# A change to a kernel

A Trainium2 kernel in raw Bass. Each change is traced through the code before it is run; then its result is given, and at the end why.

## The inputs

From the reference program:

~~~python
D_MODEL = 1024
BATCH = 1
SEQ = 256
DEPTH = 2
GRID_W = 64
CTX_LEN = 256
N_MIXERS = 4
Q_BLOCK = 128
ROPE_BASE = 10000.0
EPS = 1e-6
ADA_CHUNKS = 6
RET_HEADS = 4
RET_DK = D_MODEL // RET_HEADS
RET_DV = 2 * RET_DK
RET_CHUNK = 128
DIFF_HEADS = 8
DIFF_DH = D_MODEL // (2 * DIFF_HEADS)
DIFF_DV = 2 * DIFF_DH
NA_HEADS = 16
NA_DH = D_MODEL // NA_HEADS
NA_WIN_H = 8
NA_WIN_W = 16
MLA_HEADS = 16
MLA_Q_RANK = 256
MLA_KV_RANK = 128
MLA_NOPE = 64
MLA_ROPE = 32
MLA_V = 64
MLA_QK = MLA_NOPE + MLA_ROPE
FFN_HIDDEN = -(-8 * D_MODEL // (3 * 256)) * 256
N_MIXERS_2 = 2
D_FF = 4 * D_MODEL
CONV_WIDTH = 31
CONV_DIM = D_MODEL
MLSTM_INNER = 2 * D_MODEL
MLSTM_HEADS = 4
MLSTM_HEAD_DIM = MLSTM_INNER // MLSTM_HEADS
QKV_CONV_WIDTH = 5
CHUNK = 128
N_A = (DEPTH + 1) // 2
N_B = DEPTH // 2
ALPHA = (2 * DEPTH) ** 0.25
BETA = (8 * DEPTH) ** -0.25
LN_EPS = 1e-5
_drawn_inputs = setup_inputs
def setup_inputs(seed=0):
    out = dict(first_inputs(seed))
    for name, value in second_inputs(seed + 1).items():
        if name != "x":
            out[name + "_2"] = value
    return out
def setup_inputs(seed=0):
    import zlib
    import numpy as np
    out = dict(_drawn_inputs(seed))
    spreads = {}
    factors = {'ret_norm_g': 8.0,
     'diff_q_norm_g': 8.0,
     'diff_k_norm_g': 8.0,
     'diff_lambda': 8.0,
     'diff_subln_g': 24.052,
     'ada_b_2': 2.995,
     'conv_b_pw1_2': 8.0,
     'conv_b_dw_2': 8.0,
     'conv_ln_g_2': 35.719,
     'conv_ln_b_2': 41.824,
     'conv_b_pw2_2': 22.635,
     'ml_b_conv_2': 8.0,
     'ml_b_o_2': 26.115,
     'ml_gn_g_2': 28.546,
     'ml_skip_2': 28.586}
    for name, (base, spread) in spreads.items():
        noise = np.random.default_rng([zlib.crc32(name.encode()), seed]).standard_normal(out[name].shape)
        drawn = base * np.exp(spread * noise) if base else spread * noise
        out[name] = __import__('jax').numpy.asarray(drawn.astype(out[name].dtype))
    for name, factor in factors.items():
        out[name] = (out[name] * factor).astype(out[name].dtype)
    return out
~~~

## The kernel

This version passes the check below. Parts that the changes do not touch are left out, as marked.

~~~python
import math
from contextlib import ExitStack
import numpy as np
import concourse.bass as bass
from concourse import mybir
P = 128
D = 1024
LAT = 256
CTX = 256
TOK = LAT + CTX
DC = D // P
GRID_W = 64
RET_HEADS, RET_DK, RET_DV = 4, 256, 512
DIFF_HEADS, DIFF_DH, DIFF_DV = 8, 64, 128
FFN = 2816
FFN_C = FFN // P
MLP_HALF_C = 16
CONV_W, CONV_ROWS = 31, LAT // GRID_W
# ... lines 19 to 21 left out
CONV_OUT = CONV_IN - 2 * CONV_PAD
CONV_CTX = CONV_ROWS * ROW_PADDED
ML_INNER, ML_HEADS, ML_DH, ML_TAPS = 2048, 4, 512, 5
MLC = ML_INNER // P
ML_IN = LAT + CTX + 2 * (ML_TAPS - 1)
ML_OUT = ML_IN - (ML_TAPS - 1)
ML_CTX = LAT + ML_TAPS - 1
# ... lines 29 to 31 left out
ADA_TILES = 48
PHASES = [("ret_qk", 16), ("ret_v", 16), ("ret_g", 16), ("ret_out", 16), ("ffn0_in", 44), ("ffn0_out", 22),
          ("diff_qk", 16), ("diff_v", 8), ("diff_out", 8), ("ffn1_in", 44), ("ffn1_out", 22),
          ("pw1", 16), ("pw2", 8),
          ("mlp0a_in", 16), ("mlp0a_out", 16), ("mlp0b_in", 16), ("mlp0b_out", 16),
          ("up_x", 16), ("up_z", 16), ("ml_v", 32), ("ml_o", 64), ("ml_q", 32), ("ml_k", 32), ("down", 16),
          ("mlp1a_in", 16), ("mlp1a_out", 16), ("mlp1b_in", 16), ("mlp1b_out", 16)]
FIRST = {}
_n = 0
for _name, _count in PHASES:
    FIRST[_name] = _n
    _n += _count
N_TILES = _n
# ... lines 45 to 52 stand in the diff
_n = 0
for _name, _count in VEC_LAYOUT:
# ... lines 55 to 61 stand in the diff
    ACT = mybir.ActivationFunctionType
    ALU = mybir.AluOpType
    AX = mybir.AxisListType
    MUL, ADD, SUB, MAX, MIN = ALU.mult, ALU.add, ALU.subtract, ALU.max, ALU.min
    ctx = ExitStack()
    with ctx:
        base = (nc.sbuf_base + 31) // 32 * 32
        def at(name, shape, offset, dt=F32):
            return nc.alloc_sbuf_tensor_at(name, shape, dt, offset=base + offset)
        K = 1024
        RAW = at("w_raw", [P, SLOTS, 1024], 0)
# ... lines 73 to 75 left out
        H_AT, ARENA, TMP_AT, CONST_AT = 64 * K, 96 * K, 192 * K, 202 * K
        HHI = at("h_hi", [P, DC, TOK], H_AT, F32R)
        HLO = at("h_lo", [P, DC, TOK], H_AT + 16 * K, F32R)
        TMP = at("tmp", [P, 2560], TMP_AT)
        IDENT = at("ident", [P, P], CONST_AT)
        ONES = at("ones", [P, P], CONST_AT + 512)
# ... lines 82 to 87 stand in the diff
        ROPE = at("ret_rope", [P, 2, 2, LAT], ARENA + 64 * K)
        DECAY_E = at("ret_dist", [P, 6, 512], H_AT)
# ... lines 90 to 92 left out
        RSTAT = at("ret_stat", [P, 32], H_AT + 30 * K)
        LG = at("log_gamma", [P, 8], H_AT + 30 * K + 256)
        YHI = at("ret_y_hi", [P, 16, TOK], ARENA, F32R)
# ... lines 96 to 101 stand in the diff
        DO = at("diff_o", [P, 8, LAT], ARENA + 40 * K)
# ... lines 103 to 115 left out
        DCOL = at("diff_col", [P, 64], ARENA + 88 * K)
        CIN = at("conv_in", [P, 8, CONV_IN], ARENA)
        CACC = at("conv_acc", [P, 2, CONV_OUT], ARENA + 24 * K)
# ... lines 119 to 121 left out
        XMHI = at("xm_hi", [P, MLC, TOK], ARENA, F32R)
        XMLO = at("xm_lo", [P, MLC, TOK], ARENA + 32 * K, F32R)
# ... lines 124 to 126 left out
        MOG = at("ml_o_grp", [P, 2, 2, 1024], ARENA + 80 * K)
# ... lines 128 to 133 stand in the diff
        ROWS = at("ml_rows", [4, 16, 512], ARENA + 32 * K)
# ... lines 135 to 137 left out
        MO2 = at("ml_o2", [P, 2, 4096], H_AT)
# ... lines 139 to 145 stand in the diff
        GN_STATS, GN_AGGR = TMP[:, COLS_AT + 64:COLS_AT + 112], TMP[:, COLS_AT + 112:COLS_AT + 128]
        GN_VAR, GN_RSTD = TMP[:, COLS_AT + 128:COLS_AT + 136], TMP[:, COLS_AT + 136:COLS_AT + 144]
        GN_NMR = TMP[:, COLS_AT + 144:COLS_AT + 152]
# ... lines 149 to 154 stand in the diff
        def S(name):
            if name not in sems:
# ... lines 157 to 163 stand in the diff
            a = layer * 2 * ADA_TILES + (chunk * DC + c) * 2 + stream
# ... lines 165 to 167 left out
            return STREAMS[:T // LAT]
# ... lines 169 to 175 stand in the diff
                with eng.Fori(0, n) as i:
                    for s in range(body):
                        f(i * body + s, i, s)
            else:
                for s in range(n * body):
                    f(s, 0, s)
            for s in range(total - n * body):
                f(n * body + s, n, s)
        class Chain:
            def __init__(self, eng, sem):
                self.eng, self.sem, self.at = eng, sem, 0
            def __call__(self, ins):
                self.at = self.at + 1
                ins.then_inc(self.sem, 1)
                self.eng.wait_ge(self.sem, self.at)
# ... lines 191 to 212 stand in the diff
        @block.gpsimd
        def _(pool):
            pool.dma_start(VECS[:, :], vecs_d).then_inc(S("vecs_in"), 16)
            pool.dma_start(X[:, :, :], x_t).then_inc(S("x_in"), 16)
# ... lines 217 to 225 left out
            pool.wait_ge(S("tile_done"), FIRST["ret_g"] + COUNT["ret_g"])
# ... lines 227 to 229 left out
            pool.wait_ge(S("tile_done"), FIRST["ffn0_out"] + COUNT["ffn0_out"])
# ... lines 231 to 239 left out
            pool.wait_ge(S("tile_done"), FIRST["ffn1_out"] + COUNT["ffn1_out"])
# ... lines 241 to 251 left out
            for g in range(4):
                pool.wait_ge(S("o_done"), 4 * (g + 1))
                pool.dma_start(o_spill[:, :, 1024 * g:1024 * (g + 1)], MOG[:, g % 2, :, :])\
                    .then_inc(S(f"o_spilled{g % 2}"), 16)
# ... lines 256 to 269 stand in the diff
            mm = nc.tensor.matmul
# ... lines 271 to 289 left out
                    last.then_inc(S("tile_done"), 1)
                tiles(pe, COUNT[ph], body, tile)
            def gemm_cols(ph, T, hi, lo, ready, ready_base):
                g0, n = FIRST[ph], COUNT[ph]
                for k in range(n):
                    slot = (g0 + k) % SLOTS
                    pe.wait_ge(S("w_lo_done"), g0 + k + 1)
                    pe.wait_ge(S(ready), ready_base + k + 1)
                    for o in range(DC):
                        last = split_mm(PS[o][:, 0:T], w(slot, o * P, P), (hi[:, k, 0:T], lo[:, k, 0:T]),
                                        k == 0, k == n - 1)
                        if k == n - 1 and o < DC - 1:
                            last.then_inc(S("bank_done"), 1)
                    last.then_inc(S("tile_done"), 1)
# ... lines 304 to 317 left out
                    last.then_inc(S("tile_done"), 1)
# ... lines 319 to 323 left out
            def feature_sums(z, T, ready, ready_base, bank):
                for c in range(DC):
# ... lines 326 to 345 stand in the diff
# ... lines 346 to 387 left out
            def ffn(layer, T, q, m, xbase, in_free):
# ... lines 389 to 391 left out
# ... lines 392 to 398 stand in the diff
            pe.wait_ge(S("var_done"), 3)
            pe.wait_ge(S("diff_tab_in"), 32)
            g0 = FIRST["diff_qk"]
# ... lines 402 to 413 left out
                    last.then_inc(S("tile_done"), 1)
# ... lines 415 to 535 left out
                    last.then_inc(S("tile_done"), 1)
# ... lines 537 to 558 left out
            for d in range(2):
                for j in range(6):
                    row = ROWS[0:4, 12 + d, j * P:(j + 1) * P] if j < 4 else \
                        ROWS[0:4, 14 + d, (j - 4) * P:(j - 3) * P]
# ... lines 563 to 569 stand in the diff
                    if n >= 2:
                        pe.wait_ge(S("rb_copy"), n - 1)
                    mm(PS[5 + n % 2][:, 0:LAT], ROWS[0:4, 10, h * P:(h + 1) * P], ROWS[0:4, 14 + d, LAT:2 * LAT],
# ... lines 573 to 579 stand in the diff
# ... lines 580 to 612 left out
        def _(act):
            def f(out, in_, func, **kw):
                return nc.scalar.activation(out, in_, func, **kw)
# ... lines 616 to 619 left out
                    act.wait_ge(S("tile_done"), n - LOOKAHEAD)
                f(WHI[:, slot, :], RAW[:, slot, :], ACT.Copy).then_inc(S("w_hi_done"), 1)
            def hi_ahead(ph, t, s):
                n0 = FIRST[ph] + LOOKAHEAD
                hi(t + n0, (n0 + s) % SLOTS, first=isinstance(t, int) and t + n0 < SLOTS)
            def weights_only(ph):
                tiles(act, COUNT[ph], SLOTS, lambda t, i, s: hi_ahead(ph, t, s))
# ... lines 627 to 634 left out
            def h_hi(m, T):
                for c in range(DC):
                    act.wait_ge(S("raw_done"), m * DC + c + 1)
                    f(HHI[:, c, 0:T], tmp(c % 2, T), ACT.Copy).then_inc(S("h_hi_done"), 1)
            def log_sigmoid(q, a, e, u, l):
                act.wait_ge(S("ls_abs"), q + 1)
                f(e, a, ACT.Exp, scale=-1.0).then_inc(S("ls_exp"), 1)
# ... lines 642 to 648 stand in the diff
# ... lines 649 to 660 left out
                act.wait_ge(S("tile_done"), t + (FIRST["ret_g"] + 1))
# ... lines 662 to 683 left out
            for c in range(16):
                f(YHI[:, c, :], RG[:, c, :], ACT.Copy).then_inc(S("ret_y_hi_done"), 1)
            weights_only("ret_out")
            def ffn(layer, T, q, m, x0):
# ... lines 688 to 693 stand in the diff
                    if s % 2 == 0:
                        act.wait_ge(S("tile_done"), t + (FIRST[ph] + 1))
                        act.wait_ge(S(f"ffn{layer}_g_free"), p + 3)
# ... lines 697 to 703 stand in the diff
# ... lines 704 to 757 left out
                    act.wait_ge(S("tile_done"), FIRST["pw1"] + t + 1)
# ... lines 759 to 783 left out
                        act.wait_ge(S("tile_done"), t + (FIRST[ph] + 1))
# ... lines 785 to 795 left out
                act.wait_ge(S("tile_done"), t + (FIRST["up_x"] + 1))
# ... lines 797 to 800 left out
                act.wait_ge(S("tile_done"), t + (FIRST["up_z"] + 1))
# ... lines 802 to 804 left out
            for c in range(MLC):
                act.wait_ge(S("vt_tr"), c + 1)
# ... lines 807 to 827 stand in the diff
            for n in range(8):
                act.wait_ge(S("rb_mm"), n + 1)
                f(X[:, n, LAT:TOK], PS[5 + n % 2][:, 0:LAT], ACT.Copy).then_inc(S("rb_copy"), 1)
# ... lines 831 to 854 left out
        def _(dve):
# ... lines 856 to 858 left out
            def lo(n, slot):
                dve.wait_ge(S("w_hi_done"), n + 1)
                V.tensor_tensor(WLO[:, slot, :], RAW[:, slot, :], WHI[:, slot, :].bitcast(F32), SUB)\
                    .then_inc(S("w_lo_done"), 1)
# ... lines 863 to 870 stand in the diff
                    dve.wait_ge(S("bank_done"), banks[0])
                else:
                    dve.wait_ge(S("tile_done"), FIRST[ph] + tiles_in)
# ... lines 874 to 914 left out
            def log_sigmoid(q, x, a, e, u, l, t1, out):
# ... lines 916 to 924 left out
# ... lines 925 to 947 stand in the diff
            dve.wait_ge(S("rope_in"), 16)
            rot = tmp(4, LAT)
            for t in range(16):
                lo_ahead("ret_qk", t, t)
                dve.wait_ge(S("tile_done"), FIRST["ret_qk"] + t + 1)
# ... lines 953 to 957 left out
# ... lines 958 to 970 stand in the diff
                V.tensor_scalar(RG[:, t, :], RG[:, t, :], VECS[:, bass.ds(t + VEC["ret_norm_g"], 1)], None, MUL)\
# ... lines 972 to 977 left out
            for h in range(RET_HEADS):
# ... lines 979 to 1004 left out
                for t in range(4):
                    dve.wait_ge(S("on_t_done"), 4 * h + t + 1)
                    y = RG[:, 4 * h:4 * h + 4, t * P:(t + 1) * P]
                    V.tensor_tensor(y, PS[7][:, :].rearrange("p (f n) -> p f n", f=4), y, MUL)\
                        .then_inc(S("ret_y_done"), 1)
            dve.wait_ge(S("ret_y_done"), 16)
            for c in range(16):
# ... lines 1012 to 1025 stand in the diff
                        dve.wait_ge(S("tile_done"), t + (FIRST[ph] + 1))
# ... lines 1027 to 1038 stand in the diff
            modulate(2, TOK, 1, 0, True)
            dve.wait_ge(S("diff_tab_in"), 32)
            for t in range(16 + 3):
# ... lines 1042 to 1044 left out
                    dve.wait_ge(S("tile_done"), FIRST["diff_qk"] + t + 1)
# ... lines 1046 to 1066 left out
                if 0 <= u < 16:
                    dst = DK[:, u, 0:LAT] if u < 8 else DQ[:, u - 8, :]
                    dve.wait_ge(S("dqk_rot"), u + 1)
                    V.tensor_tensor(DRT[:, :], PS[6 + u % 2][:, 0:LAT], D_SIN, MUL)
# ... lines 1071 to 1078 stand in the diff
            own(V.tensor_tensor(DLAM[:, 0:64], DLAM[:, 0:64], DLAM[:, 64:128], MUL))
# ... lines 1080 to 1113 left out
                    V.tensor_copy(DO[:, h, :], PS[6 + h % 2][:, 0:LAT]).then_inc(S("d_ocopy"), 1)
            for h in range(DIFF_HEADS + 1):
# ... lines 1116 to 1122 left out
                if 0 <= g:
                    dve.wait_ge(S("do_std"), g + 1)
# ... lines 1125 to 1131 stand in the diff
            modulate(4, TOK, 2, 0, False, alpha=TOK)
# ... lines 1133 to 1138 left out
                dve.wait_ge(S("tile_done"), FIRST["pw1"] + t + 1)
# ... lines 1140 to 1181 left out
            def mlp(j, T, q, m, ln, x0):
                layer = 2 + j
                norm_x(ln, q, T, "ln1_g", "ln1_b", j)
                modulate(m, T, layer, 3, False, alpha=T)
                for n, half in enumerate("ab"):
# ... lines 1187 to 1192 stand in the diff
                        dve.wait_ge(S("m_sq_done"), t + (done + 1))
# ... lines 1194 to 1201 stand in the diff
# ... lines 1202 to 1215 left out
            GT = tmp(4)[0:16, :]
            def gate_add(n, mms):
                dve.wait_ge(S("gate_mm"), mms)
                if n == 0:
                    ins = V.tensor_scalar(GT, PS[0][0:16, :], vec("b_gate")[0:16, :], None, ADD)
                else:
                    ins = V.tensor_tensor(GT, PS[0][0:16, :], GT, ADD)
                ins.then_inc(S("gate_acc"), 1)
# ... lines 1224 to 1232 stand in the diff
                    bank_ready("ml_o", n, 4, 16 * (g + 1))
# ... lines 1234 to 1263 stand in the diff
                    bank_ready("ml_q", o, 8, MLC * (grp + 1))
# ... lines 1265 to 1271 stand in the diff
# ... lines 1272 to 1309 left out
            for h in range(ML_HEADS):
# ... lines 1311 to 1327 left out
                for d in range(2):
                    for t in range(2):
# ... lines 1330 to 1336 left out
# ... lines 1337 to 1343 stand in the diff
                own(V.tensor_tensor(MH[:, 0, t, :], MH[:, 0, t, :], MH[:, 1, t, :], ADD))
# ... lines 1345 to 1348 left out
            V.tensor_scalar(GN_VAR, GN_AGGR[:, 1:16:2], LN_EPS, None, ADD).then_inc(S("gn_var"), 1)
# ... lines 1350 to 1356 stand in the diff
# ... lines 1357 to 1381 left out
    consts = np.stack([ident, ones, tri_f, tri_b])
# ... lines 1383 to 1402 left out
def _rows(w):
    n = w.shape[1] // P
    return w.reshape(DC, P, n, P).transpose(2, 1, 0, 3).reshape(n, P, 1024)
def _pairs(a, b):
    return np.stack([a, b], axis=1).reshape(-1, P, 1024)
# ... lines 1408 to 1410 left out
def _chunks(v):
    return v.reshape(-1, P).T
def kernel(**inputs):
# ... lines 1414 to 1423 left out
    ret, diff, pw1 = a["ret_w_in"][0], a["diff_w_in"][0], a["conv_w_pw1_2"][0]
    up = a["ml_w_up_2"][0]
    diff_rows = _rows(diff[:, :2048])
    parts = [_rows(ret[:, :2048]), _cols(ret[:, 2048:4096]), _rows(ret[:, 4096:]), _cols(a["ret_w_out"][0]),
# ... lines 1428 to 1430 left out
             _cols(a["ml_w_q_2"][0]), _cols(a["ml_w_k_2"][0]), _cols(a["ml_w_down_2"][0]), *mlp(1),
# ... lines 1432 to 1443 stand in the diff
        "ret_norm_g": _chunks(a["ret_norm_g"][0]),
        "diff_q_g": np.tile(a["diff_q_norm_g"][0], 2)[:, None],
        "diff_k_g": np.tile(a["diff_k_norm_g"][0], 2)[:, None],
# ... lines 1447 to 1453 stand in the diff
        "b_dw": _chunks(a["conv_b_dw_2"][0]),
# ... lines 1455 to 1465 left out
    vecs = np.concatenate([named[name] for name, _ in VEC_LAYOUT], axis=1)
    assert vecs.shape == (P, N_VEC)
    consts, ret_rope, ret_decay, diff_tab, sel = _constants()
# ... lines 1469 to 1475 stand in the diff
# ... lines 1476 to 1483 left out
~~~

## The check

Each version is built for the chip and then run in the instruction-level simulator with its race detector on. The run must end, and the outputs must be finite and agree with the reference within bounds. A version can fail by a data race, a semaphore race, a deadlock, NaN or inf, wrong values, a read of memory that it has not written, or a refusal by the build. The simulator fills memory that was never written with NaN and refuses most reads of bytes that still belong to an earlier tile. The race detector takes semaphore waits and drains, with what follows from them, as order. Queue order serves between TensorE's matmuls and transposes, except in the row-tile case below; on another engine it does not order a compute instruction's write after an earlier compute instruction's read, whatever the distance. It also counts as data races, when nothing orders them, two engines on one PSUM bank and 32-partition quadrant, reads included; two matmuls from different row tiles of one tiling mode into one bank and quadrant; and two Pool instructions in which different Q7 cores both read or both write the same 16 partitions, the cores being counted from each operand's start partition. A wait on an engine's compute instruction covers its earlier compute instructions. Most reads of SBUF or PSUM bytes last written under another tensor's name are refused, padding included.

## Change 1, to the kernel above

~~~diff
--- before.py
+++ after.py
@@ -45,8 +45,9 @@
 COUNT = dict(PHASES)
 SLOTS = 4
 LOOKAHEAD = SLOTS - 1
+ADA_FIRST = 16
 VEC_LAYOUT = [("ret_norm_g", 16), ("diff_q_g", 1), ("diff_k_g", 1), ("subln_g", 1), ("ada_b", 4 * ADA_TILES),
-              ("c", 32), ("decay", 8), ("b_pw1", 16), ("w_dw", 8 * CONV_W), ("b_dw", 8), ("conv_ln_g", 8),
+              ("decay", 8), ("b_pw1", 16), ("w_dw", 8 * CONV_W), ("b_dw", 8), ("conv_ln_g", 8),
               ("conv_ln_b", 8), ("b_pw2", 8), ("ln1_g", 16), ("ln1_b", 16), ("ln2_g", 16), ("ln2_b", 16),
               ("ml_b_conv", 16), ("ml_w_conv", 16 * ML_TAPS), ("gn_g", 16), ("skip", 16), ("b_gate", 1)]
 VEC = {}
@@ -55,7 +56,7 @@
     VEC[_name] = _n
     _n += _count
 N_VEC = _n
-def program(nc, weights, ada, x_t, ctx2_t, vecs_d, consts_d, ret_rope_d, ret_decay_d, diff_tab_d, lam_d,
+def program(nc, weights, ada, c_rows_d, x_t, ctx2_t, vecs_d, consts_d, ret_rope_d, ret_decay_d, diff_tab_d, lam_d,
             b_o_d, w_gate_d, sel_d, out_d):
     F32 = mybir.dt.float32
     F32R = mybir.dt.float32r
@@ -82,6 +83,13 @@
         MOD = at("mod", [P, 4 * 2 * ADA_TILES], CONST_AT + 1024)
         VECS = at("vecs", [P, N_VEC], CONST_AT + 1024 + 1536)
         assert base + CONST_AT + 1024 + 1536 + 4 * N_VEC <= nc.sbuf_usable_end
+        def ada_area(name, offset):
+            return (at(f"ada_junk_{name}", [P, 1024], offset), at(f"ada_ring_{name}", [P, 2, 1024], offset + 4 * K),
+                    at(f"ada_rows_{name}", [P, 2, 1024], offset + 12 * K))
+        AREA_A, AREA_B = ada_area("a", ARENA + 68 * K), ada_area("b", H_AT)
+        AREA_E, AREA_F = ada_area("e", ARENA + 44 * K), ada_area("f", ARENA + 64 * K)
+        ADA_RAW = at("ada_first", [P, ADA_FIRST, 1024], ARENA)
+        C_ROWS = at("c_rows", [P, 4, 1024], ARENA + 80 * K)
         QK = at("ret_qk_sb", [P, 16, TOK], ARENA)
         RV = at("ret_v_sb", [P, 4, 2048], ARENA + 32 * K)
         RG = at("ret_gate", [P, 16, TOK], ARENA + 64 * K)
@@ -96,6 +104,8 @@
         YLO = at("ret_y_lo", [P, 16, TOK], ARENA + 32 * K, F32R)
         FHI = at("ffn_hi", [P, FFN_C, TOK], ARENA, F32R)
         FLO = at("ffn_lo", [P, FFN_C, TOK], ARENA + FFN_C * TOK * 4, F32R)
+        FHI1 = at("ffn1_hi", [P, FFN_C, LAT], ARENA, F32R)
+        FLO1 = at("ffn1_lo", [P, FFN_C, LAT], ARENA + FFN_C * LAT * 4, F32R)
         DQ = at("diff_q", [P, 8, LAT], ARENA)
         DK = at("diff_k", [P, 8, TOK], ARENA + 8 * K)
         DV = at("diff_v", [P, 4, 1024], ARENA + 24 * K)
@@ -128,6 +138,7 @@
         XCL = at("ml_xc_lat", [P, MLC, LAT], ARENA + 64 * K)
         MQ = at("ml_q", [P, MLC, LAT], ARENA + 80 * K)
         MQC = at("ml_q_ctx", [P, 8, LAT], TMP_AT)
+        XC = at("ml_xc", [P, MLC, TOK], H_AT)
         MK = at("ml_k", [P, MLC, TOK], H_AT)
         MV2 = at("ml_v2", [P, 4, 2048], ARENA)
         MH = at("ml_h", [P, 2, 2, 2048], ARENA + 32 * K)
@@ -139,7 +150,7 @@
         MZ2 = at("ml_z2", [P, MLC, LAT], ARENA + 80 * K)
         MYHI = at("ml_y_hi", [P, MLC, LAT], ARENA, F32R)
         MYLO = at("ml_y_lo", [P, MLC, LAT], ARENA + 16 * K, F32R)
-        M_PAD, M_ACC, M_XC = TMP[:, 0:ML_IN], TMP[:, 520:520 + ML_OUT], TMP[:, 1040:1040 + TOK]
+        M_PAD, M_ACC = TMP[:, 0:ML_IN], TMP[:, 520:520 + ML_OUT]
         COLS_AT = 4 * 512
         M_COLS, M_TRI = TMP[:, COLS_AT:COLS_AT + 48], TMP[:, COLS_AT + 256:COLS_AT + 512]
         M_DEN, M_NEG = TMP[:, COLS_AT + 48:COLS_AT + 49], TMP[:, COLS_AT + 49:COLS_AT + 50]
@@ -149,6 +160,7 @@
         LS_RET = [TMP[:, COLS_AT + 8 * i:COLS_AT + 8 * i + 8] for i in range(5)]
         z_spill = nc.dram_tensor("z_spill", (P, MLC, LAT), F32).ap()
         v_spill = nc.dram_tensor("v_spill", (P, 4, 2048), F32).ap()
+        c_spill = nc.dram_tensor("c_spill", (P, 4, 1024), F32).ap()
         o_spill = nc.dram_tensor("o_spill", (P, 2, 4096), F32).ap()
         PS = [ctx.enter_context(nc.psum_tensor(f"bank{i}", [P, 512], F32)) for i in range(8)]
         sems = {}
@@ -157,7 +169,7 @@
                 sems[name] = ctx.enter_context(nc.semaphore(name))
             return sems[name]
         raw_full = [S(f"raw_full{s}") for s in range(SLOTS)]
-        ADA_ROUNDS = 4 * ADA_TILES // SLOTS
+        ada_full = [S(f"ada_full{s}") for s in range(2)]
         def vec(name, c=0, n=1):
             return VECS[:, VEC[name] + c:VEC[name] + c + n]
         def mod(layer, chunk, c, stream):
@@ -169,7 +181,7 @@
         def tmp(i, n=512):
             return TMP[:, 512 * i:512 * i + n]
         def raw_full_value(n, slot):
-            return 16 * (ADA_ROUNDS + 1) + 4 * (n - slot)
+            return 4 * (n - slot) + 16
         def tiles(eng, total, body, f):
             n = total // body
             if n > 1:
@@ -191,22 +203,70 @@
         block = ctx.enter_context(nc.Block())
         @block.sync
         def _(sp):
-            for s in range(SLOTS):
-                sp.dma_start(RAW[:, s, :], ada[s]).then_inc(raw_full[s], 16)
-            with sp.Fori(1, ADA_ROUNDS) as i:
-                for s in range(SLOTS):
-                    sp.wait_ge(S("ada_used"), i * SLOTS + (s + 1 - SLOTS))
-                    sp.dma_start(RAW[:, s, :], ada[i * SLOTS + s]).then_inc(raw_full[s], 16)
-            for s in range(SLOTS):
-                sp.wait_ge(S("ada_used"), 4 * ADA_TILES + s + 1 - SLOTS)
-                sp.dma_start(RAW[:, s, :], weights[s]).then_inc(raw_full[s], 16)
-            with sp.Fori(1, N_TILES // SLOTS) as i:
-                for s in range(SLOTS):
-                    sp.wait_ge(S("w_lo_done"), i * SLOTS + (s + 1 - SLOTS))
-                    sp.dma_start(RAW[:, s, :], weights[i * SLOTS + s]).then_inc(raw_full[s], 16)
-            for n in range(N_TILES, N_TILES + LOOKAHEAD):
+            sp.dma_start(C_ROWS[:, 0:2, :], c_rows_d[:, 0:2, :]).then_inc(S("c_rows_in"), 16)
+            for n in range(ADA_FIRST):
+                sp.dma_start(ADA_RAW[:, n, :], ada[n]).then_inc(S(f"ada_first{n // DC}"), 16)
+            for n in range(SLOTS):
+                sp.dma_start(RAW[:, n, :], weights[n]).then_inc(raw_full[n], 16)
+            sp.dma_start(C_ROWS[:, 2:4, :], c_rows_d[:, 2:4, :]).then_inc(S("c_rows2_in"), 16)
+            for n in range(SLOTS, SLOTS + LOOKAHEAD):
                 sp.wait_ge(S("w_lo_done"), n + 1 - SLOTS)
                 sp.dma_start(RAW[:, n % SLOTS, :], weights[n]).then_inc(raw_full[n % SLOTS], 16)
+            def load_ada(g, slot, area):
+                sp.dma_start(area[1][:, slot, :], ada[g + ADA_FIRST]).then_inc(ada_full[slot], 16)
+            def rows_and_ada(g, layer, area):
+                first = 0 if layer < 2 else 2
+                sp.dma_start(area[2][:, :, :], c_spill[:, first:first + 2, :]).then_inc(S("c_rows_back"), 16)
+                for slot in range(2):
+                    load_ada(g + slot, slot, area)
+            def load_phase(ph, n_ada=0, g0=0, area=None, goes_on=False):
+                n0 = FIRST[ph] + SLOTS + LOOKAHEAD
+                total = COUNT[ph] - (SLOTS if ph == PHASES[-1][0] else 0)
+                paired = n_ada if goes_on or not n_ada else n_ada - 4
+                def step(t, s, with_ada):
+                    slot = (n0 + s) % SLOTS
+                    sp.wait_ge(S("w_lo_done"), t + (n0 + 1 - SLOTS))
+                    sp.dma_start(RAW[:, slot, :], weights[t + n0]).then_inc(raw_full[slot], 16)
+                    if with_ada:
+                        sp.wait_ge(S("ada_used"), t + (g0 + 1))
+                        load_ada(t + (g0 + 2), s % 2, area)
+                tiles(sp, paired, 4, lambda t, i, s: step(t, s, True))
+                for t in range(paired, n_ada):
+                    step(t, t, t < n_ada - 2)
+                tiles(sp, total - n_ada, 4, lambda t, i, s: step(t + n_ada, s + n_ada, False))
+            for slot in range(2):
+                load_ada(slot, slot, AREA_A)
+            load_phase("ret_qk", 16, 0, AREA_A, goes_on=True)
+            sp.wait_ge(S("silu_c_done"), 2)
+            sp.dma_start(c_spill, C_ROWS[:, :, :]).then_inc(S("c_spilled"), 16)
+            load_phase("ret_v", 16, 16, AREA_A)
+            load_phase("ret_g")
+            sp.wait_ge(S("c_spilled"), 16)
+            sp.wait_ge(S("ret_y_done"), 16)
+            rows_and_ada(32, 1, AREA_B)
+            load_phase("ret_out", 16, 32, AREA_B)
+            load_phase("ffn0_in")
+            sp.wait_ge(S("tile_done"), FIRST["ffn0_out"])
+            rows_and_ada(48, 1, AREA_B)
+            load_phase("ffn0_out", 16, 48, AREA_B)
+            load_phase("diff_qk")
+            rows_and_ada(64, 1, AREA_E)
+            load_phase("diff_v", 8, 64, AREA_E)
+            sp.wait_ge(S("d_ocopy"), DIFF_HEADS)
+            rows_and_ada(72, 1, AREA_F)
+            load_phase("diff_out", 8, 72, AREA_F)
+            sp.wait_ge(S("tile_done"), FIRST["ffn1_in"])
+            rows_and_ada(80, 3, AREA_E)
+            load_phase("ffn1_in", 44, 80, AREA_E, goes_on=True)
+            load_phase("ffn1_out", 4, 124, AREA_E)
+            load_phase("pw1")
+            load_phase("pw2")
+            rows_and_ada(128, 3, AREA_F)
+            load_phase("mlp0a_in", 16, 128, AREA_F, goes_on=True)
+            load_phase("mlp0a_out", 16, 144, AREA_F, goes_on=True)
+            load_phase("mlp0b_in", 16, 160, AREA_F)
+            for ph, _ in PHASES[PHASES.index(("mlp0b_out", 16)):]:
+                load_phase(ph)
             sp.wait_ge(S("x_final"), DC)
             sp.dma_start(out_d, X[:, :, 0:LAT]).then_inc(S("out_stored"), 16)
             sp.wait_ge(S("out_stored"), 16)
@@ -256,14 +316,14 @@
             pool.wait_ge(S("tile_done"), FIRST["ml_k"] + COUNT["ml_k"])
             pool.wait_ge(S("v_spilled"), 16)
             pool.dma_start(MV2[:, :, :], v_spill).then_inc(S("v_back"), 16)
-            pool.dma_start(ROWS[0:4, 10, :], sel_d).then_inc(S("sel_in"), 16)
+            pool.dma_start(ROWS[0:4, 10, :], sel_d).then_inc(S("v_back"), 16)
             pool.wait_ge(S("rows_done"), 2)
             pool.dma_start(tmp(4)[:, 256:512], consts_d[2:4].rearrange("a p n -> p a n")).then_inc(S("tri_in"), 16)
             pool.wait_ge(S("ml_scores_done"), ML_HEADS)
             for g in range(2):
                 pool.wait_ge(S(f"o_spilled{g}"), 32)
             pool.dma_start(MO2[:, :, :], o_spill).then_inc(S("o_back"), 16)
-            pool.dma_start(MZ2[:, :, :], z_spill).then_inc(S("z_back"), 16)
+            pool.dma_start(MZ2[:, :, :], z_spill).then_inc(S("o_back"), 16)
             lo_split(7, LAT)
         @block.tensor
         def _(pe):
@@ -326,20 +386,8 @@
                     pe.wait_ge(S(ready), ready_base + c + 1)
                     last = mm(PS[bank][:, 0:T], ONES[:, :], z[:, c, 0:T], start=c == 0, stop=c == DC - 1)
                 last.then_inc(S("ln_sum_done"), 1)
-            pe.wait_ge(S("silu_c_done"), 1)
-            for blk in range(2):
-                with pe.Fori(0, 2 * ADA_TILES // 8) as i:
-                    for s in range(8):
-                        slot = s % SLOTS
-                        pe.wait_ge(raw_full[slot], i * 32 + (16 * (blk * 24 + s // SLOTS) + 16))
-                        for k in range(DC):
-                            last = mm(PS[7][:, bass.ds(i * 16 + (blk * 192 + 2 * s), 2)],
-                                      RAW[:, slot, k * P:(k + 1) * P],
-                                      vec("c", blk * 16 + 2 * k, 2), start=k == 0, stop=k == DC - 1)
-                        last.then_inc(S("ada_used"), 1)
             pe.wait_ge(S("consts_in"), 32)
             square_sums(0, TOK, 0)
-            pe.wait_ge(S("mod_done"), 1)
             pe.wait_ge(S("var_done"), 1)
             gemm_rows("ret_qk", TOK, 0, ["qk_free"], 16)
             for grp in range(2):
@@ -392,7 +440,8 @@
                 gemm_rows(f"ffn{layer}_in", T, m, in_free)
                 for name in in_free:
                     pe.wait_ge(S(name), 4 + 22)
-                gemm_cols(f"ffn{layer}_out", T, FHI, FLO, f"f_lo_done{layer}", 0)
+                fhi, flo = (FHI, FLO) if layer == 0 else (FHI1, FLO1)
+                gemm_cols(f"ffn{layer}_out", T, fhi, flo, "f_lo_done", FFN_C * layer)
             ffn(0, TOK, 1, 1, 8, ["ffn0_a_free", "ffn0_g_free"])
             pe.wait_ge(S("x_upd"), 16)
             square_sums(2, TOK, 0)
@@ -563,7 +612,7 @@
                     last = mm(PS[4][:, (d * 6 + j) * 4:(d * 6 + j) * 4 + 4], row, IDENT[0:4, 0:4],
                               start=True, stop=True)
             last.then_inc(S("ml_cols"), 1)
-            pe.wait_ge(S("sel_in"), 16)
+            pe.wait_ge(S("v_back"), 32)
             for d in range(2):
                 for h in range(ML_HEADS):
                     n = d * 4 + h
@@ -573,7 +622,6 @@
                        start=True, stop=True).then_inc(S("rb_mm"), 1)
             pe.wait_ge(S("rb_copy"), 8)
             pe.wait_ge(S("ml_cols_copy"), 1)
-            pe.wait_ge(S("v_back"), 16)
             for h in range(ML_HEADS):
                 if h:
                     pe.wait_ge(S("ml_p"), 4 * h)
@@ -642,7 +690,10 @@
                 act.wait_ge(S("ls_u"), q + 1)
                 f(l, u, ACT.Ln).then_inc(S("ls_ln"), 1)
             act.wait_ge(S("vecs_in"), 16)
-            f(vec("c", 0, 32), vec("c", 0, 32), ACT.Silu).then_inc(S("silu_c_done"), 1)
+            act.wait_ge(S("c_rows_in"), 16)
+            f(C_ROWS[:, 0:2, :], C_ROWS[:, 0:2, :], ACT.Silu).then_inc(S("silu_c_done"), 1)
+            act.wait_ge(S("c_rows2_in"), 16)
+            f(C_ROWS[:, 2:4, :], C_ROWS[:, 2:4, :], ACT.Silu).then_inc(S("silu_c_done"), 1)
             act.wait_ge(S("x_in"), 16)
             for n in range(LOOKAHEAD):
                 hi(n, n, first=True)
@@ -688,6 +739,7 @@
                 squares(q, T, X, "x_upd", x0)
                 h_hi(m, T)
                 ph = f"ffn{layer}_in"
+                fhi = FHI if layer == 0 else FHI1
                 def tile(t, i, s):
                     hi_ahead(ph, t, s)
                     p = i * 4 + s // 2
@@ -697,7 +749,7 @@
                         f(tmp(3 + s // 2 % 2, T), PS[s][:, 0:T], ACT.Silu).then_inc(S(f"ffn{layer}_a_free"), 1)
                     else:
                         act.wait_ge(S(f"ffn{layer}_g_free"), p + 5)
-                        f(FHI[:, p, 0:T], tmp(s // 2 % 2, T), ACT.Copy).then_inc(S(f"f_hi_done{layer}"), 1)
+                        f(fhi[:, p, 0:T], tmp(s // 2 % 2, T), ACT.Copy).then_inc(S("f_hi_done"), 1)
                 tiles(act, COUNT[ph], 8, tile)
                 weights_only(f"ffn{layer}_out")
             ffn(0, TOK, 1, 1, 0)
@@ -807,21 +859,28 @@
                 if c >= 2:
                     act.wait_ge(S("gate_mm"), c - 1)
                 f(tmp(c % 2), PS[1 + c % 2][:, :], ACT.Copy).then_inc(S("vt_done"), 1)
+            def x_conv(k):
+                act.wait_ge(S("mconv_done"), k + 1)
+                f(XC[:, k, 0:LAT], M_ACC[:, 0:LAT], ACT.Silu, bias=vec("ml_b_conv", k))
+                f(XC[:, k, LAT:TOK], M_ACC[:, ML_CTX:ML_CTX + CTX], ACT.Silu, bias=vec("ml_b_conv", k))\
+                    .then_inc(S("xc_done"), 1)
             for g in range(4):
                 for k in range(16):
-                    hi_ahead("ml_o", 16 * g + k, 16 * g + k)
+                    t = 16 * g + k
+                    hi_ahead("ml_o", t, t)
+                    if t >= 5 and t % 4 == 1:
+                        x_conv((t - 5) // 4)
                 for n in range(4):
                     t, half = n // 2, n % 2
                     o = MOG[:, g % 2, t, half * 512:(half + 1) * 512]
                     act.wait_ge(S("o_add"), 4 * g + n + 1)
                     f(o, o, ACT.Sigmoid).then_inc(S("o_done"), 1)
+            x_conv(MLC - 1)
+            act.wait_ge(S("tile_done"), FIRST["ml_q"])
             for k in range(32):
                 hi_ahead("ml_q", k, k)
                 if k < MLC:
-                    act.wait_ge(S("mconv_done"), k + 1)
-                    f(M_XC[:, 0:LAT], M_ACC[:, 0:LAT], ACT.Silu, bias=vec("ml_b_conv", k))
-                    own(f(M_XC[:, LAT:TOK], M_ACC[:, ML_CTX:ML_CTX + CTX], ACT.Silu, bias=vec("ml_b_conv", k)))
-                    f(XMHI[:, k, :], M_XC, ACT.Copy).then_inc(S("xc_hi_done"), 1)
+                    f(XMHI[:, k, :], XC[:, k, :], ACT.Copy).then_inc(S("xc_hi_done"), 1)
             weights_only("ml_k")
             for d in range(2):
                 log_sigmoid(1 + d, ROWS[0:4, 4, :], ROWS[0:4, 5, :], ROWS[0:4, 6, :], ROWS[0:4, 7, :])
@@ -863,8 +922,32 @@
             def lo_ahead(ph, t, s):
                 n0 = FIRST[ph] + LOOKAHEAD
                 lo(t + n0, (n0 + s) % SLOTS)
-            def weights_only(ph):
-                tiles(dve, COUNT[ph], SLOTS, lambda t, i, s: lo_ahead(ph, t, s))
+            def ada_product(a, tile, area):
+                junk, _, rows = area
+                for st in range(2):
+                    ins = V.scalar_tensor_tensor(junk[:, :] if st == 0 else tile, tile, 1.0, rows[:, st, :], MUL, MUL,
+                                                 accum_out=MOD[:, bass.ds(a * 2 + st, 1)])
+                return ins
+            def ada_tile(t, i, s, body, g0, area):
+                dve.wait_ge(ada_full[s % 2], i * (8 * body) + 16 * ((g0 + s) // 2 + 1))
+                if g0 or not isinstance(t, int) or t:
+                    dve.wait_ge(S("ada_used"), t + g0)
+                ada_product(t + (g0 + ADA_FIRST), area[1][:, s % 2, :], area).then_inc(S("ada_used"), 1)
+            def ada_finish(a0, a1):
+                for st in range(2):
+                    own(V.tensor_tensor(MOD[:, 2 * a0 + st:2 * a1:2], MOD[:, 2 * a0 + st:2 * a1:2],
+                                        vec("ada_b", a0, a1 - a0), ADD))
+                for a in range(a0, a1, DC):
+                    if a // DC % 6 in (1, 4):
+                        own(V.tensor_scalar(MOD[:, 2 * a:2 * (a + DC)], MOD[:, 2 * a:2 * (a + DC)], 1.0, None, ADD))
+            def rows_back(n):
+                dve.wait_ge(S("c_rows_back"), 16 * n)
+            def weights_only(ph, n_ada=0, g0=0, area=None):
+                def both(t, i, s):
+                    lo_ahead(ph, t, s)
+                    ada_tile(t, i, s, SLOTS, g0, area)
+                tiles(dve, n_ada, SLOTS, both)
+                tiles(dve, COUNT[ph] - n_ada, SLOTS, lambda t, i, s: lo_ahead(ph, t + n_ada, s + n_ada))
             def bank_ready(ph, o, n_banks, tiles_in):
                 if o < n_banks - 1:
                     banks[0] += 1
@@ -925,23 +1008,14 @@
                 own(V.tensor_tensor(e, e, l, ADD))
                 own(V.tensor_scalar(a, x, 0.0, None, MIN))
                 own(V.tensor_tensor(out, a, e, SUB))
+            dve.wait_ge(S("silu_c_done"), 1)
+            for n in range(ADA_FIRST):
+                dve.wait_ge(S(f"ada_first{n // DC}"), 16 * DC)
+                own(ada_product(n, ADA_RAW[:, n, :], AREA_A))
+            dve.wait_ge(S("vecs_in"), 16)
+            ada_finish(0, ADA_FIRST)
             for n in range(LOOKAHEAD):
                 lo(n, n)
-            dve.wait_ge(S("ada_used"), 4 * ADA_TILES)
-            dve.wait_ge(S("vecs_in"), 16)
-            for layer in range(4):
-                a, b = layer * 2 * ADA_TILES, (layer + 1) * 2 * ADA_TILES
-                for st in range(2):
-                    own(V.tensor_tensor(MOD[:, a + st:b:2], PS[7][:, a + st:b:2],
-                                        vec("ada_b", layer * ADA_TILES, ADA_TILES), ADD))
-                for chunk in (1, 4):
-                    scales = MOD[:, a + 2 * DC * chunk:a + 2 * DC * (chunk + 1)]
-                    last = V.tensor_scalar(scales, scales, 1.0, None, ADD)
-                    if (layer, chunk) == (3, 4):
-                        last.then_inc(S("mod_done"), 1)
-                        dve.wait_ge(S("mod_done"), 1)
-                    else:
-                        own(last)
             dve.wait_ge(S("x_in"), 16)
             variance(0, TOK, 0, EPS)
             modulate(0, TOK, 0, 0, True)
@@ -958,13 +1032,17 @@
                 dve.wait_ge(S("qk_free"), 8 + t + 1)
                 V.tensor_tensor(QK[:, t, 0:LAT], QK[:, t, 0:LAT], rot, ADD).then_inc(S("qk_rope_done"), 1)
                 dve.wait_ge(S("qk_rope_done"), t + 1)
+                ada_tile(t, 0, t, 16, 0, AREA_A)
             for grp in range(2):
                 for k in range(8):
                     lo_ahead("ret_v", 8 * grp + k, 8 * grp + k)
+                    ada_tile(8 * grp + k, 0, 8 * grp + k, 16, 16, AREA_A)
                 for b in range(8):
                     bank_ready("ret_v", b, 8, 8 * (grp + 1))
                     V.tensor_copy(RV[:, b // 2, 1024 * grp + 512 * (b % 2):1024 * grp + 512 * (b % 2) + 512],
                                   PS[b][:, :]).then_inc(S("rv_free"), 1)
+            dve.wait_ge(S("ada_used"), 32)
+            ada_finish(ADA_FIRST, 48)
             def ret_gate(t, i, s):
                 lo_ahead("ret_g", t, s)
                 dve.wait_ge(S("rg_free"), t + 9)
@@ -1012,14 +1090,20 @@
                 dve.wait_ge(S("ret_y_hi_done"), c + 1)
                 V.tensor_tensor(YLO[:, c, :], RG[:, c, :], YHI[:, c, :].bitcast(F32), SUB)\
                     .then_inc(S("ret_y_lo_done"), 1)
-            weights_only("ret_out")
+            rows_back(1)
+            weights_only("ret_out", 16, 32, AREA_B)
+            dve.wait_ge(S("ada_used"), 48)
+            ada_finish(48, 64)
             residual("ret_out", TOK, 0, 2, 0)
             def ffn(layer, T, q, m, x0):
                 variance(q, T, 0, EPS)
                 modulate(m, T, layer, 3, True)
                 ph = f"ffn{layer}_in"
+                fhi, flo = (FHI, FLO) if layer == 0 else (FHI1, FLO1)
                 def tile(t, i, s):
                     lo_ahead(ph, t, s)
+                    if layer == 1:
+                        ada_tile(t, i, s, 8, 80, AREA_E)
                     if s % 2:
                         p = i * 4 + s // 2
                         raw = tmp(s // 2 % 2, T)
@@ -1027,12 +1111,22 @@
                         dve.wait_ge(S(f"ffn{layer}_a_free"), p + 5)
                         V.tensor_tensor(raw, PS[s][:, 0:T], tmp(3 + s // 2 % 2, T), MUL)\
                             .then_inc(S(f"ffn{layer}_g_free"), 1)
-                        dve.wait_ge(S(f"f_hi_done{layer}"), p + 1)
-                        V.tensor_tensor(FLO[:, p, 0:T], raw, FHI[:, p, 0:T].bitcast(F32), SUB)\
-                            .then_inc(S(f"f_lo_done{layer}"), 1)
-                        dve.wait_ge(S(f"f_lo_done{layer}"), p + 1)
+                        dve.wait_ge(S("f_hi_done"), p + (FFN_C * layer + 1))
+                        V.tensor_tensor(flo[:, p, 0:T], raw, fhi[:, p, 0:T].bitcast(F32), SUB)\
+                            .then_inc(S("f_lo_done"), 1)
+                        dve.wait_ge(S("f_lo_done"), p + (FFN_C * layer + 1))
+                if layer == 1:
+                    rows_back(5)
                 tiles(dve, COUNT[ph], 8, tile)
-                weights_only(f"ffn{layer}_out")
+                if layer == 0:
+                    rows_back(2)
+                    weights_only("ffn0_out", 16, 48, AREA_B)
+                    dve.wait_ge(S("ada_used"), 64)
+                    ada_finish(64, 80)
+                else:
+                    weights_only("ffn1_out", 4, 124, AREA_E)
+                    dve.wait_ge(S("ada_used"), 128)
+                    ada_finish(96, 144)
                 residual(f"ffn{layer}_out", T, layer, 5, x0)
             ffn(0, TOK, 1, 1, 8)
             variance(2, TOK, 0, EPS)
@@ -1071,8 +1165,12 @@
                     own(V.tensor_tensor(dst, dst, D_COS, MUL))
                     V.tensor_tensor(dst, dst, DRT[:, :], ADD).then_inc(S("dqk_rope"), 1)
                     dve.wait_ge(S("dqk_rope"), u + 1)
+            rows_back(3)
             for k in range(8):
                 lo_ahead("diff_v", k, k)
+                ada_tile(k, 0, k, 8, 64, AREA_E)
+            dve.wait_ge(S("ada_used"), 72)
+            ada_finish(80, 88)
             for b in range(8):
                 bank_ready("diff_v", b, 8, 8)
                 V.tensor_copy(DV[:, b // 2, 512 * (b % 2):512 * (b % 2) + 512], PS[b][:, :]).then_inc(S("dv_free"), 1)
@@ -1125,7 +1223,10 @@
                     own(V.reciprocal(tmp(1 + g % 2, LAT), tmp(1 + g % 2, LAT)))
                     V.scalar_tensor_tensor(DO[:, g, :], DO[:, g, :], DCOL[:, 1:2], tmp(1 + g % 2, LAT), MUL, MUL)\
                         .then_inc(S("do_norm"), 1)
-            weights_only("diff_out")
+            rows_back(4)
+            weights_only("diff_out", 8, 72, AREA_F)
+            dve.wait_ge(S("ada_used"), 80)
+            ada_finish(88, 96)
             residual("diff_out", LAT, 1, 2, 16)
             ffn(1, LAT, 3, 3, 24)
             dve.wait_ge(S("ctx2_in"), 16)
@@ -1187,6 +1288,8 @@
                     ph, free, done = f"mlp{j}{half}_in", S(f"mlp{j}{half}_free"), 16 * (2 * j + n)
                     def tile(t, i, s):
                         lo_ahead(ph, t, s)
+                        if j == 0:
+                            ada_tile(t, i, s, 8, 128 + 32 * n, AREA_F)
                         raw, r = tmp(s % 2, T), tmp(3 + s % 2, T)
                         dve.wait_ge(S("m_relu_done"), t + (done + 1))
                         V.tensor_tensor(raw, r, r, MUL).then_inc(S("m_sq_done"), 1)
@@ -1194,8 +1297,16 @@
                         dve.wait_ge(S("m_hi_done"), t + (done + 1))
                         V.tensor_tensor(MLO[:, t, 0:T], raw, MHI[:, t, 0:T].bitcast(F32), SUB).then_inc(free, 1)
                         dve.wait_ge(free, t + 9)
+                    if j == 0 and n == 0:
+                        rows_back(6)
                     tiles(dve, 16, 8, tile)
-                    weights_only(f"mlp{j}{half}_out")
+                    if j == 0 and n == 0:
+                        weights_only("mlp0a_out", 16, 144, AREA_F)
+                    else:
+                        weights_only(f"mlp{j}{half}_out")
+                    if j == 0 and n == 1:
+                        dve.wait_ge(S("ada_used"), 176)
+                        ada_finish(144, 192)
                     residual(f"mlp{j}{half}_out", T, layer, 5, x0 + 8 * n)
                 norm_x(ln + 1, q + 1, T, "ln2_g", "ln2_b", j, final=j == 1)
             mlp(0, TOK, 5, 5, 1, 40)
@@ -1224,9 +1335,29 @@
                 dve.wait_ge(S("gate_acc"), n + 1)
             gate_add(0, 16)
             dve.wait_ge(S("b_o_in"), 16)
+            own(V.memset(M_PAD, 0.0))
+            dve.wait_ge(S("v_spilled"), 16)
+            def conv_chunk(k):
+                for dst, cols in ((2, slice(0, LAT)), (ML_CTX + 2, slice(LAT, TOK))):
+                    last = V.tensor_tensor(M_PAD[:, dst:dst + LAT], XMHI[:, k, cols].bitcast(F32),
+                                           XMLO[:, k, cols].bitcast(F32), ADD)
+                own(last)
+                if k:
+                    dve.wait_ge(S("xc_done"), k)
+                for j in range(ML_TAPS):
+                    x_j, w_j = M_PAD[:, j:j + ML_OUT], vec("ml_w_conv", k * ML_TAPS + j)
+                    if j == 0:
+                        own(V.tensor_scalar(M_ACC, x_j, w_j, None, MUL))
+                    elif j < ML_TAPS - 1:
+                        own(V.scalar_tensor_tensor(M_ACC, x_j, w_j, M_ACC, MUL, ADD))
+                    else:
+                        V.scalar_tensor_tensor(M_ACC, x_j, w_j, M_ACC, MUL, ADD).then_inc(S("mconv_done"), 1)
+                        dve.wait_ge(S("mconv_done"), k + 1)
             for g in range(4):
                 for k in range(16):
                     lo_ahead("ml_o", 16 * g + k, 16 * g + k)
+                    if k % 4 == 3:
+                        conv_chunk(4 * g + k // 4)
                 if g >= 2:
                     dve.wait_ge(S(f"o_spilled{g % 2}"), 16)
                 for n in range(4):
@@ -1234,30 +1365,17 @@
                     a = 1024 * g + 512 * (n % 2)
                     V.tensor_tensor(MOG[:, g % 2, n // 2, 512 * (n % 2):512 * (n % 2) + 512], PS[4 * (g % 2) + n][:, :],
                                     BO[:, a:a + 512], ADD).then_inc(S("o_add"), 1)
-            own(V.memset(M_PAD, 0.0))
-            dve.wait_ge(S("o_add"), 16)
             for grp in range(2):
                 for k in range(MLC):
                     lo_ahead("ml_q", MLC * grp + k, MLC * grp + k)
-                    if grp:
-                        continue
-                    for dst, cols in ((2, slice(0, LAT)), (ML_CTX + 2, slice(LAT, TOK))):
-                        own(V.tensor_tensor(M_PAD[:, dst:dst + LAT], XMHI[:, k, cols].bitcast(F32),
-                                            XMLO[:, k, cols].bitcast(F32), ADD))
-                    for j in range(ML_TAPS):
-                        x_j, w_j = M_PAD[:, j:j + ML_OUT], vec("ml_w_conv", k * ML_TAPS + j)
-                        if j == 0:
-                            own(V.tensor_scalar(M_ACC, x_j, w_j, None, MUL))
-                        elif j < ML_TAPS - 1:
-                            own(V.scalar_tensor_tensor(M_ACC, x_j, w_j, M_ACC, MUL, ADD))
-                        else:
-                            V.scalar_tensor_tensor(M_ACC, x_j, w_j, M_ACC, MUL, ADD).then_inc(S("mconv_done"), 1)
-                    dve.wait_ge(S("xc_hi_done"), k + 1)
-                    own(V.tensor_copy(XCL[:, k, :], M_XC[:, 0:LAT]))
-                    V.tensor_tensor(XMLO[:, k, :], M_XC, XMHI[:, k, :].bitcast(F32), SUB).then_inc(S("xc_lo_done"), 1)
-                    dve.wait_ge(S("xc_lo_done"), k + 1)
-                for g in range(2):
-                    dve.wait_ge(S(f"o_spilled{g}"), 32)
+                    if grp == 0:
+                        dve.wait_ge(S("xc_hi_done"), k + 1)
+                        V.tensor_tensor(XMLO[:, k, :], XC[:, k, :], XMHI[:, k, :].bitcast(F32), SUB)\
+                            .then_inc(S("xc_lo_done"), 1)
+                if grp == 0:
+                    for g in range(2):
+                        dve.wait_ge(S(f"o_spilled{g}"), 32)
+                    own(V.tensor_copy(XCL[:, :, :], XC[:, :, 0:LAT]))
                 if grp:
                     dve.wait_ge(S("gate_mm"), 32)
                 for o in range(DC):
@@ -1265,7 +1383,6 @@
                     V.tensor_copy(MQ[:, 8 * grp + o, :], PS[o][:, 0:LAT])
                     V.tensor_copy(MQC[:, o, :], PS[o][:, LAT:TOK]).then_inc(S("q_done"), 1)
                 gate_add(1 + grp, 16 + 16 * (grp + 1))
-            dve.wait_ge(S("v_spilled"), 16)
             for grp in range(2):
                 for k in range(MLC):
                     lo_ahead("ml_k", MLC * grp + k, MLC * grp + k)
@@ -1337,7 +1454,7 @@
                         V.tensor_scalar(MH[:, d, t, 512 * h:512 * (h + 1)], PS[6 + n % 2][:, :], den, None, MUL)\
                             .then_inc(S("ml_h_done"), 1)
                         dve.wait_ge(S("ml_h_done"), n + 1)
-            dve.wait_ge(S("o_back"), 16)
+            dve.wait_ge(S("o_back"), 32)
             for t in range(2):
                 for d in range(2):
                     own(V.tensor_tensor(MH[:, d, t, :], MH[:, d, t, :], MO2[:, t, 2048 * d:2048 * (d + 1)], MUL))
@@ -1350,7 +1467,6 @@
             dve.wait_ge(S("gn_std"), 1)
             own(V.reciprocal(GN_RSTD, GN_VAR))
             V.scalar_tensor_tensor(GN_NMR, GN_AGGR[:, 0:16:2], -1.0, GN_RSTD, MUL, MUL).then_inc(S("gn_nmr"), 1)
-            dve.wait_ge(S("z_back"), 16)
             for c in range(MLC):
                 y = tmp(c % 2, LAT)
                 if c >= 2:
@@ -1432,12 +1548,13 @@
              np.zeros((LOOKAHEAD, P, 1024), f32)]
     weights = np.concatenate(parts)
     assert weights.shape[0] == N_TILES + LOOKAHEAD
-    ada = np.concatenate([_rows(a["ada_w"][0]), _rows(a["ada_w"][1]), _rows(a["ada_w_2"][0]), _rows(a["ada_w_2"][1])])
+    ada = np.concatenate([w.T.reshape(ADA_TILES, P, D) for w in (a["ada_w"][0], a["ada_w"][1],
+                                                                 a["ada_w_2"][0], a["ada_w_2"][1])])
+    c_rows = np.broadcast_to(np.stack([a["c"][0], a["c_ctx"], a["c_2"][0], a["c_ctx_2"]])[None], (P, 4, D))
     def tokens(x):
         return x.T.reshape(DC, P, -1).transpose(1, 0, 2)
     x_t = np.concatenate([tokens(a["x"][0]), tokens(a["ctx"][0])], axis=2)
     ctx2_t = tokens(a["ctx_2"][0])
-    c_cols = [np.stack([_chunks(a["c" + s][0]), _chunks(a["c_ctx" + s])], axis=2).reshape(P, 16) for s in ("", "_2")]
     b_gate = np.zeros((P, 1), f32)
     b_gate[:16, 0] = a["ml_b_gate_2"][0]
     named = {
@@ -1447,7 +1564,6 @@
         "subln_g": a["diff_subln_g"][0][:, None],
         "ada_b": np.concatenate([_chunks(a["ada_b"][0]), _chunks(a["ada_b"][1]), _chunks(a["ada_b_2"][0]),
                                  _chunks(a["ada_b_2"][1])], axis=1),
-        "c": np.concatenate(c_cols, axis=1),
         "decay": np.broadcast_to(a["ret_decay_logit"][0].reshape(1, 8), (P, 8)),
         "b_pw1": _chunks(a["conv_b_pw1_2"][0]),
         "w_dw": a["conv_w_dw_2"][0].T.reshape(DC, P, CONV_W).transpose(1, 0, 2).reshape(P, -1),
@@ -1469,7 +1585,7 @@
     lam = np.broadcast_to(a["diff_lambda"][0].reshape(1, 256), (P, 256))
     b_o = np.broadcast_to(a["ml_b_o_2"][0].reshape(1, 4096), (P, 4096))
     w_gate = a["ml_w_gate_2"][0].reshape(3, MLC, P, 16).transpose(2, 0, 1, 3).reshape(P, 3, 256)
-    arrays = {"weights": weights, "ada": ada, "x_t": x_t, "ctx2_t": ctx2_t, "vecs": vecs, "consts": consts,
+    arrays = {"weights": weights, "ada": ada, "c_rows": c_rows, "x_t": x_t, "ctx2_t": ctx2_t, "vecs": vecs, "consts": consts,
               "ret_rope": ret_rope, "ret_decay": ret_decay, "diff_tab": diff_tab, "lam": lam, "b_o": b_o,
               "w_gate": w_gate, "sel": sel}
     arrays = {k: np.ascontiguousarray(v) for k, v in arrays.items()}
~~~

### Trace

1. The diff, in order.
- Constants: `ADA_FIRST = 16`. "c" leaves `VEC_LAYOUT`, so `VECS` shrinks by 32 columns.
- SBUF names: `ada_junk_*`, `ada_ring_*` and `ada_rows_*` for areas a, b, e, f; `ADA_RAW` (64 KiB at ARENA), `C_ROWS` (16 KiB at ARENA+80K), `FHI1`/`FLO1`, `XC` at H_AT. `M_XC` goes. `c_spill` is new in DRAM.
- Semaphores: `ada_full[0..1]`; `raw_full_value` becomes `4 * (n - slot) + 16`.
- sync: the ada and weight loads are rewritten as `load_phase`/`rows_and_ada`.
- gpsimd: `sel_in` folds into `v_back`, `z_back` into `o_back`.
- tensor: the ada matmuls into `PS[7]` and the `silu_c_done`/`mod_done` waits go; layer 1 uses `FHI1`/`FLO1`.
- scalar: Silu runs on `C_ROWS`; `x_conv` moves into ml_o.
- vector: `ada_product`, `ada_tile`, `ada_finish` replace the PSUM path; `conv_chunk` moves into ml_o.
- host: `ada` is transposed, `c_rows` is added.

2. Weight counts. The phases sum to 64+66+32+66+24+64+32+32+64+64+16+64 = 588. The new loader issues 4, then 3, then one per tile of each phase less 4 in the last: 7 + 588 - 4 = 591 = N_TILES + LOOKAHEAD. For n = 0, 4, 588 in slot 0, `raw_full_value` gives 16, 32, 2368; slot 0 has received 1, 2, 148 loads, which is 16, 32, 2368. The counts close.

3. Ada ring counts. Area a, g = 0 and 1: `load_ada(0)` and `load_ada(1)` put 16 in each `ada_full`. `ada_tile(0)` waits 16*(0//2+1) = 16 on slot 0. The load for g = 2 waits `ada_used >= 1`, then makes slot 0 reach 32; `ada_tile(2)` waits 32. For ret_v, t = 0, g0 = 16: the wait is 16*9 = 144 and slot 0 holds nine loads. In ret_v, `paired` is 12, and the tail `range(12, 16)` loads at t = 12 and 13 only, so the last g is 31. With 16 + 16 tiles, the wait `ada_used >= 32` is met. Each slot has one load in flight, so no wait mixes two increments.

4. Does the start deadlock? Sync issues C_ROWS, 16 ada tiles and four weights with no wait. Its first wait is `w_lo_done >= 1`. Vector reaches `lo(0, 0)` after the first products, which need `silu_c_done >= 1` and `ada_first0/1 >= 128`. Each `ada_first` semaphore takes eight DMAs at 16, so 128 means all have landed. Scalar needs `c_rows_in` and `c_rows2_in`, both issued before sync's first wait. No cycle stands there.

5. Operands of `scalar_tensor_tensor` with `accum_out=MOD[:, ...]`: all are SBUF fp32 starting at partition 0; `junk`, `tile` and `rows[:, st, :]` have 1024 elements a partition. The immediate 1.0 is a plain scalar, and one PSUM input at most is respected since there is none. No printed line makes these illegal.

6. Who writes the bytes of the first product? Vector runs `dve.wait_ge(S("silu_c_done"), 1)` and then `own(ada_product(n, ADA_RAW[:, n, :], AREA_A))`. In `ada_product`, `junk, _, rows = area`. The third member of AREA_A is `at("ada_rows_a", [P, 2, 1024], offset + 12 * K)`, with offset ARENA+68K: ARENA+80K to +88K. `tile` is `ada_first`, written by the sync DMA under that name, so that input is sound.

7. Is `ada_rows_a` ever written? `load_ada` writes only `area[1]`. `rows_and_ada` writes `area[2]`, and its calls take AREA_B, AREA_E and AREA_F, never AREA_A. The writers of ARENA+80K..88K before the product are `sp.dma_start(C_ROWS[:, 0:2, :], ...)` and `f(C_ROWS[:, 0:2, :], ..., ACT.Silu)`, both under `c_rows`. The addresses agree (stream 0 at +80K, stream 1 at +84K) and `silu_c_done` orders the values, but the tensor read is `ada_rows_a` and the last writer is `c_rows`. The check refuses most reads of bytes last written under another tensor's name. This is met by n = 0, st = 0, vector's first product, on every schedule.

8. The same helper with st = 0 and st = 1: the first instruction reads `tile` and writes `junk`; the second reads and writes `tile`. Only the second carries an increment, and nothing waits between them. The Trainium skill's VectorE page says the DRAIN between vector instructions is no data-visibility fence, and the check says that queue order does not order a write after an earlier read on this engine. That is a write-after-read race on `ADA_RAW[:, 0, :]`, one instruction later than step 7.

9. Does the spill of `C_ROWS` end before its bytes are reused? Sync issues `sp.dma_start(c_spill, C_ROWS[:, :, :])` after ret_qk and waits `c_spilled` only after `load_phase("ret_g")`. `RG` sits at ARENA+64K, so `RG[:, 8, :]` is at +80K, inside `C_ROWS`. Printed vector lines write `RG` during ret_g; no printed wait on `c_spilled` precedes that. The scalar lines of ret_g are partly left out. A second data race is likely, long after step 7.

10. The moved convolution. `conv_chunk(0)` comes at k = 3, after the memset with `own`. Two writes of disjoint `M_PAD` ranges precede `own(last)`. The earlier reads of `M_PAD` end with `mconv_done >= k + 1`. `M_ACC` is rewritten only after `xc_done >= k`. Scalar runs `x_conv(0)` at t = 5 and `x_conv(14)` at t = 61, then `x_conv(15)` after group 3. Vector's chunk 15 is at t = 63, before the group 3 `o_add`, so there is no cycle.

11. `XC` is written by scalar under its own name; the `XMHI` copy and the `XMLO` subtraction read that name. Before overwriting `XMHI`, scalar waits `tile_done >= FIRST["ml_q"]`, so the ml_o matmuls have ended, and `x_conv(15)` required all `mconv_done`. The name rule is satisfied here.

12. Merged DMA semaphores: tensor waits `v_back >= 32` and vector `o_back >= 32`, each the full total of two DMAs. The DMA page of the Trainium skill warns about partial counts on a shared semaphore; the full total leaves no such gap.

13. Weighing. Counts and start order close, and no build refusal shows. The first fault is the read of `ada_rows_a`, whose bytes were only ever written as `c_rows`; it comes at vector's first instruction and depends on no timing. The in-place race of step 8 follows at the next instruction, and the spill race later. The forecast is a refused read of memory not written under its own name.

Verdict before the run: it reads memory that it has not written, or goes out of bounds (chance of passing: 4 in 100).

### Result

The version read memory that it had not written, or went out of bounds.

~~~text
RuntimeError: Attempt to read data for sbuf tensor ada_rows_a_62 (id: 19) accessed memory that's potentially conflicting with
  - c_rows_73 (line 71, 
~~~

## Why change 1 failed

Another version passed the same check. Against the failing version:

~~~diff
--- before.py
+++ after.py
@@ -86,10 +86,11 @@
         def ada_area(name, offset):
             return (at(f"ada_junk_{name}", [P, 1024], offset), at(f"ada_ring_{name}", [P, 2, 1024], offset + 4 * K),
                     at(f"ada_rows_{name}", [P, 2, 1024], offset + 12 * K))
-        AREA_A, AREA_B = ada_area("a", ARENA + 68 * K), ada_area("b", H_AT)
-        AREA_E, AREA_F = ada_area("e", ARENA + 44 * K), ada_area("f", ARENA + 64 * K)
+        C_ROWS = at("c_rows", [P, 4, 1024], ARENA + 80 * K)
+        AREA_A = (at("ada_junk_a", [P, 1024], ARENA + 68 * K), at("ada_ring_a", [P, 2, 1024], ARENA + 72 * K),
+                  C_ROWS[:, 0:2, :])
+        AREA_B, AREA_E, AREA_F = (ada_area("b", H_AT), ada_area("e", ARENA + 44 * K), ada_area("f", ARENA + 64 * K))
         ADA_RAW = at("ada_first", [P, ADA_FIRST, 1024], ARENA)
-        C_ROWS = at("c_rows", [P, 4, 1024], ARENA + 80 * K)
         QK = at("ret_qk_sb", [P, 16, TOK], ARENA)
         RV = at("ret_v_sb", [P, 4, 2048], ARENA + 32 * K)
         RG = at("ret_gate", [P, 16, TOK], ARENA + 64 * K)
@@ -216,6 +217,7 @@
                 sp.dma_start(area[1][:, slot, :], ada[g + ADA_FIRST]).then_inc(ada_full[slot], 16)
             def rows_and_ada(g, layer, area):
                 first = 0 if layer < 2 else 2
+                sp.wait_ge(S("ada_used"), g)
                 sp.dma_start(area[2][:, :, :], c_spill[:, first:first + 2, :]).then_inc(S("c_rows_back"), 16)
                 for slot in range(2):
                     load_ada(g + slot, slot, area)
~~~

The rule comes from the check and the message: most reads of SBUF or PSUM bytes last written under another tensor's name are refused. `AREA_A` came from `ada_area("a", ARENA + 68 * K)`, whose third member is `ada_rows_a` at ARENA+80K to +88K. Nothing writes that name: `load_ada` fills `area[1]`, and `rows_and_ada` is called only with areas B, E and F. The bytes there were put in by the DMA into `C_ROWS[:, 0:2, :]` and by its Silu, both as `c_rows`, also at ARENA+80K. After `silu_c_done`, vector's `ada_product(0, ADA_RAW[:, 0, :], AREA_A)` reads `rows[:, 0, :]`, the first such read. The message names exactly this pair, `ada_rows_a` and `c_rows`.

The repair defines `C_ROWS` first and makes the third member of `AREA_A` the view `C_ROWS[:, 0:2, :]`, keeping junk at +68K and ring at +72K. Address, shape and values stay the same, so this part gives the checker the true name and corrects no data. The second hunk, `sp.wait_ge(S("ada_used"), g)` in `rows_and_ada`, is a separate change: `rows_and_ada` is first called after `load_phase("ret_g")` and never with `AREA_A`, so it neither makes nor removes the refused read. By the code a chip would read the intended bytes: the layouts coincide and `dve.wait_ge(S("silu_c_done"), 1)` orders them. For this fault only the checker objects; no chip run was made.

The trace in hindsight. Step 7 decided it, with the address from step 6; the message confirms the pair.

Step 8 is false in "That is a write-after-read race": the passing version keeps both unwaited instructions of `ada_product`, and its race detector reports nothing. Why is not shown, and the pass does not settle the chip. Step 13 repeats this in "The in-place race of step 8 follows at the next instruction".

Step 9's address is right (8 × 2 KiB above +64K is +80K), but its "second data race is likely" rested on left-out ret_g lines. The passing version keeps that spill and its late wait and reports no race, so "the spill race later" in step 13 is false for this checker too.

Step 3 follows area A only, and "Each slot has one load in flight" does not carry over to every change of area. Before `rows_and_ada(80, 3, AREA_E)`, the failing version's sync waits cover the weight split of the last diff_out tile, but not `ada_tile` for g = 79, which vector issues after that split. The load of g = 81 can therefore add to `ada_full[1]` while that of g = 79 is still in flight. The added `ada_used` wait closes this gap, which the trace missed; the failing run stopped before it.

The sums 588, 591, 2368 and 144 recount correctly.

To carry over. When a change lays several named SBUF tensors over one region through a helper, check for each member of each use that something writes it under that same name before its first read, even where address and values agree.
